# A change to a kernel

A Trainium2 kernel in raw Bass. Each change is traced through the code before it is run; then its result is given, and at the end why.

## The inputs

From the reference program:

~~~python
D_MODEL = 1024
BATCH = 1
SEQ = 512
DEPTH = 2
DEC_BATCH = 8
DEC_SEQ = 1
PAST_LEN = 1024
PAGE_SIZE = 128
N_MIXERS = 2
N_NSA_LAYERS = (DEPTH + 1) // 2
N_SSM_LAYERS = DEPTH // 2
N_HEADS = 16
HEAD_DIM = 64
N_KV_HEADS = 4
GROUP = N_HEADS // N_KV_HEADS
CMP_BLOCK = 32
CMP_STRIDE = 16
CMP_RATIO = CMP_BLOCK // CMP_STRIDE
SEL_BLOCK = 64
TOP_N = 16
WINDOW = 512
Q_CHUNK = 64
ROPE_THETA = 10000.0
Q_W = N_HEADS * HEAD_DIM
KV_W = N_KV_HEADS * HEAD_DIM
IN_W = Q_W + 6 * KV_W + 3 * N_HEADS
SSM_GROUP = 16
SSM_GROUPS = D_MODEL // SSM_GROUP
SSM_STATE = 64
D_FF = 4 * D_MODEL
EPS = 1e-6
NEG = -1e30
FORCE = 1e9
kernel_name = 'nsa_s5_hybrid_decoder_step'
~~~

The reference program's inputs, by name, type and shape:

~~~text
x_prompt: float32 [1, 512, 1024]
x_sample: float32 [8, 1, 1024]
cache_kv_cmp: float32 [1, 80, 128, 2, 4, 64]
cache_kv_sel: float32 [1, 80, 128, 2, 4, 64]
cache_kv_win: float32 [1, 8, 512, 2, 4, 64]
state_ssm: float32 [1, 8, 2, 64, 64]
page_table: int32 [8, 8]
norm_g: float32 [2, 4, 1024]
mlp_w1: float32 [2, 1024, 4096]
mlp_w2: float32 [2, 4096, 1024]
nsa_w_in: float32 [1, 1024, 2608]
nsa_w_o: float32 [1, 1024, 1024]
nsa_cmp_w1: float32 [1, 2, 2048, 64]
nsa_cmp_w2: float32 [1, 2, 64, 64]
nsa_cmp_pe: float32 [1, 2, 32, 64]
s5_a_re: float32 [1, 64, 64]
s5_a_im: float32 [1, 64, 64]
s5_log_dt: float32 [1, 64]
s5_b_re: float32 [1, 64, 64, 16]
s5_b_im: float32 [1, 64, 64, 16]
s5_c_re: float32 [1, 64, 16, 64]
s5_c_im: float32 [1, 64, 16, 64]
s5_d: float32 [1, 1024]
s5_w_glu: float32 [1, 1024, 1024]
s5_b_glu: float32 [1, 1024]
~~~

## The kernel

This version passes the check below. Parts that the changes do not touch are left out, as marked.

~~~python
from contextlib import ExitStack, contextmanager
import numpy as np
import concourse.bass as bass
from concourse import mybir
F32 = mybir.dt.float32
I32 = mybir.dt.int32
ACT = mybir.ActivationFunctionType
ALU = mybir.AluOpType
AX = mybir.AxisListType
P = 128
D = 1024
SEQ = 512
NB = 8
T = SEQ + NB
HALF = T // 2
KD = D // P
QT = SEQ // P
DFF = 4 * D
KF = DFF // P
# ... lines 20 to 71 left out
class Core:
    def __init__(self, nc, ctx, dram):
        self.nc, self.ctx, self.dram, self.sems = nc, ctx, dram, []
        self.psum = ctx.enter_context(nc.psum_tensor("psum", [P, 8, 512], F32))
    def buf(self, name, shape, dt=F32, ctx=None):
# ... lines 77 to 93 left out
CK = 8
NG = 512
MF = D // P
# ... lines 97 to 99 left out
PASSES = 3
KC = CK // 2
def stage_out_mlp(c, layer, w_mix, x, y, places, first, tables):
    nc, ps = c.nc, c.psum
    A_FILLS = 2 * MF
    GROUPS_U = DFF // NG
    PAIRS = 2 * (GROUPS_U - 1)
    MOVED = PAIRS - 3
    NCHUNK = KF // CK
    STEPS = PASSES * NCHUNK
    LAST = MF - 2
# ... lines 111 to 119 left out
    filled, up_done, step_done, last_filled = (c.sem(f"{name}_{s}") for s in ("bank_filled", "up_product_done", "down_product_done", "last_bank_filled"))
# ... lines 121 to 123 left out
    p1_kept, down_joined, y_scaled = c.sem(f"{name}_down_product_kept"), c.sem(f"{name}_down_products_joined"), c.sem(f"{name}_y_scaled")
    squared, added, summed, rooted, recip, scaled, joined, h_squared, h_added = (
        {r: c.sem(f"{name}_{r}_{s}") for r in ("mix", "down")}
        for s in ("squared", "added", "summed", "rooted", "recip", "scaled", "joined", "h_squared", "h_added"))
    h_summed = c.sem(f"{name}_h_summed")
    t_moved = c.sem(f"{name}_up_t_moved")
    x_ready, h_taken, h_read = c.sem(f"{name}_x_ready"), c.sem(f"{name}_h_taken"), c.sem(f"{name}_h_read")
    h_recip = c.sem(f"{name}_h_recip")
    def cols(h):
        return slice(h * HALF, (h + 1) * HALF)
    def gain(which, k):
        at = (layer * 4 + which) * KD + k
        return c.g_cols[:, at:at + 1]
    hid = c.place(f"{name}_hidden", [P, KF, T], places["hidden"])
    w = [first_w, c.place(f"{name}_w1", [P, CK, NG], places["w1"])]
    temps = places["temps"]
    tmp = c.place(f"{name}_tmp", [P, 4, HALF], temps)
    sq, hsq, acc, hacc, rs, hrs = (c.place(f"{name}_{n}", [P, 2, HALF], temps + (4 + 2 * i) * HALF * 4)
                                   for i, n in enumerate(("sq", "hsq", "acc", "hacc", "rs", "hrs")))
    c.hacc = hacc
    ssm = Ssm(c, tables, joined["down"], h_squared["down"], y_scaled, rooted["down"])
# ... lines 145 to 149 left out
              x[:].rearrange("p k t -> p (k t)").rearrange("p (i k t) -> p i k t", i=4, k=KC)]
    p1_up, u2_up, u3_up, u4_up = sq[:, 0], hsq[:, 0], hsq[:, 1], hacc[:, 0]
    t_up = (hacc[:, 1], sq[:, 1], acc[:, 0], acc[:, 1])
# ... lines 153 to 160 stand in the diff
        return w[(3 + q // 2) % 2], at, NG // 2 + at
    def down_slot(d):
        at = d % 2 * (NG // 2)
# ... lines 164 to 166 left out
    def x_sum(q, i, k):
# ... lines 168 to 170 left out
            return late_t[0][:, i * KC + k]
        if i == 2:
            return late_t[1][:, k]
# ... lines 174 to 180 stand in the diff
            stored = 0
            for j in range(1, 2 + GROUPS_U):
                if 2 <= j < 5:
                    sp.wait_ge(filled, 8 * (j - 1))
                elif j >= 5:
# ... lines 186 to 191 left out
                for n in range(2 * j - 4, 2 * j - 2) if j >= 2 else ():
                    b, half = divmod(n, 2)
                    rows = slice(0, WIN // 2) if half == 0 else slice(WIN // 2, WIN - 1)
# ... lines 195 to 199 left out
            for d in range(STEPS + NCHUNK):
# ... lines 201 to 204 left out
                elif d >= 4:
                    sp.wait_ge(step_done, 7 * (d - 4) + 5)
                    sp.wait_ge(w_sums, 4 * (PAIRS + d - 3))
                r, chunk = divmod(d, NCHUNK)
                wt, at, _ = down_slot(d)
                sp.dma_start(wt[:, :, at:at + 2 * P], down_w[:, chunk * CK:(chunk + 1) * CK, r * 2 * P:(r + 1) * 2 * P]).then_inc(d_landed[d % 4], 16)
                if 4 <= d < 4 + L:
                    tables.sp_spread_k(sp, d - 4)
            sp.wait_ge(step_done, 7 * STEPS)
            ssm.sp_states(sp)
# ... lines 215 to 221 stand in the diff
        def _(pe):
            def start_bank(n):
                if 8 <= n < A_FILLS + 8:
# ... lines 225 to 229 left out
            def product(n, s, k, src, kk, last):
                h, m = n % 8 // 4, n % 4
                if kk == 0:
                    start_bank(n)
                mm = nc.tensor.matmul(ps[:, n % 8, 0:HALF], w[s][:, k, m * P:(m + 1) * P], src[:, kk, cols(h)],
                                      start=(kk == 0), stop=(kk == last))
                if kk == last:
                    mm.then_inc(filled, 1)
            def sum_squares(r, h, n):
                pe.wait_ge(added[r], n)
                nc.tensor.matmul(ps[:, SUM_BANKS[r][h], 0:HALF], c.ones[:], acc[:, h], start=True, stop=True).then_inc(summed[r], 1)
            def sum_h_squares(h):
                pe.wait_ge(h_added["mix"], KD * (h + 1))
                nc.tensor.matmul(ps[:, H_BANKS[h], 0:HALF], c.ones[:], hacc[:, h], start=True, stop=True).then_inc(h_summed, 1)
# ... lines 244 to 263 left out
            for h in range(2):
                for k in range(KD):
                    pe.wait_ge(x_ready, h * KD + k + 1)
# ... lines 267 to 275 left out
            for q in range(PAIRS):
                wt, lo, hi = up_slot(q)
# ... lines 278 to 330 left out
            def first_use(r, e):
# ... lines 332 to 336 left out
                else:
                    pe.wait_ge(down_joined, 7 * (r - 1) + e)
            for st in range(STEPS):
                wt, lo, hi = down_slot(st)
# ... lines 341 to 349 left out
                elif fresh:
                    pe.wait_ge(p1_kept, r)
                part(B1, lambda k: wt[:, k, lo:lo + P], lambda k: hid[:, k0 + k, cols(0)], fresh, ends, step_done)
                if fresh:
                    first_use(r, 1)
                part(B2, lambda k: wt[:, KC + k, lo:lo + P], lambda k: hid[:, k0 + KC + k, cols(0)], fresh, ends, step_done)
# ... lines 356 to 368 left out
                part(B4, lambda k: wt[:, KC + k, hi:hi + P], lambda k: t[:, 3, k], fresh, ends, step_done)
                if fresh:
                    first_use(r, 6)
                part(B5, lambda k: s[:, 0, k], lambda k: t[:, 0, k], fresh, ends, step_done)
                pe.wait_ge(w_sums, ws + 4)
# ... lines 374 to 407 stand in the diff
            def square(r, n, src):
                if n >= 2:
                    act.wait_ge(added[r], n - 1)
                nc.scalar.activation(sq[:, n % 2], src, ACT.Square).then_inc(squared[r], 1)
# ... lines 412 to 414 left out
                square("mix", n, bank)
                nc.scalar.copy(y[:, n // 8 * 4 + n % 4, cols(n % 8 // 4)], bank).then_inc(mix_kept, 1)
            def square_y(n):
# ... lines 418 to 431 stand in the diff
            def relu(i, src):
                if i >= 4:
                    act.wait_ge(hid_done, i - 3)
                nc.scalar.activation(tmp[:, i % 4], src, ACT.Relu).then_inc(relued, 1)
            def hide(i, tile, h):
                act.wait_ge(relued, i + 1)
                nc.scalar.activation(hid[:, tile, cols(h)], tmp[:, i % 4], ACT.Square).then_inc(hid_done, 1)
# ... lines 439 to 443 left out
            root("mix", 0)
            keep_mix(13)
            feed("mix", 0, 0, 3)
            keep_mix(14)
            feed("mix", 0, 3, 5)
            keep_mix(15)
            feed("mix", 0, 5, 6)
            root("mix", 1)
            feed("mix", 0, 6, 8)
            feed("mix", 1, 0, 8)
# ... lines 454 to 459 left out
            for q in range(PAIRS):
# ... lines 461 to 465 left out
                for e in range(4):
# ... lines 467 to 471 left out
                    elif e == 3:
# ... lines 473 to 484 left out
            for r in range(PASSES):
                act.wait_ge(step_done, 7 * (NCHUNK * r + NCHUNK - 1) + 1)
                if r:
                    act.wait_ge(down_joined, 7 * (r - 1) + 2)
# ... lines 489 to 501 stand in the diff
            ve = nc.vector
            def add(r, n, h):
                dve.wait_ge(squared[r], n + 1)
                if n == (0, 4 if r == "mix" else 2)[h]:
                    ve.tensor_copy(acc[:, h], sq[:, n % 2]).then_inc(added[r], 1)
                else:
                    dve.wait_ge(added[r], n)
                    ve.tensor_add(acc[:, h], acc[:, h], sq[:, n % 2]).then_inc(added[r], 1)
            def add_mix(n):
                add("mix", n, n % 8 // 4)
            def add_down(n):
                add("down", n, n % 4 // 2)
            def inverse(r, h):
                dve.wait_ge(rooted[r], h + 1)
                ve.reciprocal(rs[:, h], rs[:, h]).then_inc(recip[r], 1)
                dve.wait_ge(recip[r], h + 1)
            def h_square_read(h):
                dve.wait_ge(h_summed, h + 1)
                ve.tensor_scalar(hrs[:, h], ps[:, H_BANKS[h], 0:HALF], EPS, None, ALU.add).then_inc(h_read, 1)
            def h_square_inverse(h):
                dve.wait_ge(h_read, h + 1)
                ve.reciprocal(hrs[:, h], hrs[:, h]).then_inc(h_recip, 1)
# ... lines 524 to 536 stand in the diff
                            ve.tensor_copy(hacc[:, h], hsq[:, k % 2]).then_inc(h_added[r], 1)
                        else:
                            dve.wait_ge(h_added[r], h * KD + k)
                            ve.tensor_add(hacc[:, h], hacc[:, h], hsq[:, k % 2]).then_inc(h_added[r], 1)
            def weight_sum(i, e):
                s = sums_of(i)
                wt, lo, hi = up_slot(i) if i < PAIRS else down_slot(i - PAIRS)
                a11, a12 = wt[:, 0:KC, lo:lo + P], wt[:, KC:CK, lo:lo + P]
                a21, a22 = wt[:, 0:KC, hi:hi + P], wt[:, KC:CK, hi:hi + P]
# ... lines 546 to 553 left out
                elif i >= PAIRS + 2:
# ... lines 555 to 557 left out
                elif e == 1:
                    ve.tensor_add(s[:, 0], a21, a22).then_inc(w_sums, 1)
                elif e == 2:
# ... lines 561 to 565 left out
            def first_x_sums(t, src, k0, sem):
                ve.tensor_sub(t[:, 0], src[:, k0:k0 + KC, cols(1)], src[:, k0:k0 + KC, cols(0)]).then_inc(sem, 1)
                ve.tensor_sub(t[:, 2], src[:, k0 + KC:k0 + CK, cols(1)], src[:, k0:k0 + KC, cols(1)]).then_inc(sem, 1)
            def next_x_sums(t, src, k0, sem, n):
                dve.wait_ge(sem, n + 1)
                ve.tensor_sub(t[:, 1], src[:, k0 + KC:k0 + CK, cols(1)], t[:, 0]).then_inc(sem, 1)
                dve.wait_ge(sem, n + 3)
                ve.tensor_sub(t[:, 3], src[:, k0 + KC:k0 + CK, cols(0)], t[:, 1]).then_inc(sem, 1)
# ... lines 574 to 605 left out
            dve.wait_ge(x_ready, 2 * KD)
# ... lines 607 to 641 left out
            for s in range(STEPS):
                r, chunk = divmod(s, NCHUNK)
                done = 7 * s
                def joined_product(dst, bank, kept, n, at):
                    dve.wait_ge(step_done, done + at)
                    if n:
                        dve.wait_ge(down_joined, 7 * r + n)
                    ve.tensor_add(dst, ps[:, bank, 0:HALF], kept).then_inc(down_joined, 1)
                def scale_y(n, after):
                    tile, h = y_tile(n)
                    dve.wait_ge(down_joined, after)
                    ve.tensor_mul(y[:, tile, cols(h)], y[:, tile, cols(h)], hrs[:, h]).then_inc(y_scaled, 1)
                ends = chunk == NCHUNK - 1
# ... lines 655 to 670 left out
                if ends:
                    joined_product(y[:, hi, cols(0)], B4, u3_down, 3, 5)
                    joined_product(y[:, hi, cols(1)], B5, u3_down, 4, 6)
                    joined_product(u4_down, B5, u2_down, 5, 6)
                    joined_product(y[:, lo, cols(1)], B3, u4_down, 6, 7)
                    for i, after in enumerate((1, 4, 5, 7)):
# ... lines 677 to 701 stand in the diff
            tables.pool(pool, lambda eng: eng.wait_ge(x_ready, 2 * KD), lambda eng: eng.wait_ge(step_done, 7 * STEPS))
            ssm.pool(pool)
def stage_glu_mlp(c, layer, w_mix, x, y, places, first, bias):
    nc, ps = c.nc, c.psum
    A_FILLS = 2 * MF
    GROUPS_U = DFF // NG
    PAIRS = 2 * (GROUPS_U - 1)
    NCHUNK = KF // CK
    STEPS = PASSES * NCHUNK
    LAST = MF - 2
# ... lines 712 to 717 left out
    filled, up_done, step_done, last_filled = (c.sem(f"{name}_{s}") for s in ("bank_filled", "up_product_done", "down_product_done", "last_bank_filled"))
# ... lines 719 to 722 left out
    p1_kept, down_joined, last_kept = c.sem(f"{name}_down_product_kept"), c.sem(f"{name}_down_products_joined"), c.sem(f"{name}_last_kept")
    squared, added, summed, rooted, recip, scaled, joined = (
        {r: c.sem(f"{name}_{r}_{s}") for r in ("mix", "down")}
        for s in ("squared", "added", "summed", "rooted", "recip", "scaled", "joined"))
    x_ready = c.sem(f"{name}_x_ready")
    h_squared, h_added, h_summed, h_rooted, h_recip = (
        c.sem(f"{name}_{s}") for s in ("h_squared", "h_added", "h_summed", "h_rooted", "h_recip"))
    y_turned, act_kept, rows_done, y_gained, y_written = (c.sem(f"{name}_y_{s}") for s in ("turned", "kept_act", "rows_done", "gained", "written"))
    def cols(h):
        return slice(h * HALF, (h + 1) * HALF)
    def tokens(buf, which):
        return buf[:].rearrange("p h t -> p (h t)")[:, which]
    def width(part):
        return PARTS[part].stop - PARTS[part].start
    def gain(which, k):
        at = (layer * 4 + which) * KD + k
        return c.g_cols[:, at:at + 1]
    hid = c.place(f"{name}_hidden", [P, KF, T], places["hidden"])
# ... lines 741 to 743 left out
    sq, hsq, acc, hacc, rs, hrs = (c.place(f"{name}_{n}", [P, 2, HALF], temps + (4 + 2 * i) * HALF * 4)
                                   for i, n in enumerate(("sq", "hsq", "acc", "hacc", "rs", "hrs")))
    sums = c.place(f"{name}_w_sums", [P, 2, 4, KC, P], places["sums"])
# ... lines 747 to 753 left out
    PARTS = [slice(HALF, T), slice(P, HALF), slice(0, P)]
    LAST_BANKS = [(0, 1), (2, 6), (4, 5)]
    SUM_BANKS = {"mix": (0, 4), "down": (7, 7, 7)}
    ROW_BANKS = {"h0": (3, 5), 3: (0, 1), 4: (3, 2), 2: (0, 1), 1: (3, 6), 0: (2, 4)}
    def up_slot(q):
        at = q % 2 * P
        return w[(3 + q // 2) % 2], at, NG // 2 + at
    def down_slot(d):
        at = d % 2 * (NG // 2)
# ... lines 763 to 766 left out
    with nc.Block() as block:
        @block.sync
        def _(sp):
# ... lines 770 to 777 left out
            for d in range(STEPS + NCHUNK):
# ... lines 779 to 786 left out
                wt, at, _ = down_slot(d)
                sp.dma_start(wt[:, :, at:at + 2 * P], down_w[:, chunk * CK:(chunk + 1) * CK, r * 2 * P:(r + 1) * 2 * P]).then_inc(d_landed[d % 4], 16)
# ... lines 789 to 792 left out
            for kk in range(2):
                sp.wait_ge(rows_done, kk + 1)
# ... lines 795 to 798 left out
        def _(pe):
# ... lines 800 to 812 left out
            def sum_squares(r, h, n):
                pe.wait_ge(added[r], n)
                nc.tensor.matmul(ps[:, SUM_BANKS[r][h], 0:HALF], c.ones[:], acc[:, h], start=True, stop=True).then_inc(summed[r], 1)
            def sum_h_squares(h, bank):
                pe.wait_ge(h_added, KD * (h + 1))
                nc.tensor.matmul(ps[:, bank, 0:HALF], c.ones[:], hacc[:, h], start=True, stop=True).then_inc(h_summed, 1)
# ... lines 819 to 837 left out
            for h in range(2):
                for k in range(KD):
                    pe.wait_ge(x_ready, h * KD + k + 1)
# ... lines 841 to 849 left out
            for q in range(PAIRS):
                wt, lo, hi = up_slot(q)
# ... lines 852 to 890 left out
            for st in range(STEPS):
                wt, lo, hi = down_slot(st)
# ... lines 893 to 927 left out
            def last_products(part, m, chunk):
                wt, lo, hi = down_slot(STEPS + chunk)
                at = (lo, hi)[m]
                for k in range(CK):
                    kk = chunk * CK + k
                    mm = nc.tensor.matmul(ps[:, LAST_BANKS[part][m], 0:width(part)], wt[:, k, at:at + P], hid[:, kk, PARTS[part]],
                                          start=(kk == 0), stop=(kk == KF - 1))
                if chunk == NCHUNK - 1:
                    mm.then_inc(last_filled, 1)
            def sum_part(part, n):
                pe.wait_ge(added["down"], n)
                nc.tensor.matmul(ps[:, SUM_BANKS["down"][part], 0:width(part)], c.ones[:], tokens(acc, PARTS[part]),
                                 start=True, stop=True).then_inc(summed["down"], 1)
# ... lines 941 to 948 left out
            pe.wait_ge(p1_kept, PASSES)
            for chunk in range(NCHUNK):
# ... lines 951 to 953 left out
                if chunk == 0:
                    pe.wait_ge(down_joined, 7 * (PASSES - 1) + 1)
                last_products(0, 1, chunk)
            pe.wait_ge(down_joined, 7 * PASSES)
# ... lines 958 to 964 left out
            for chunk in range(NCHUNK):
                last_products(2, 0, chunk)
                if chunk == 0:
                    pe.wait_ge(rooted["down"], 1)
                    sum_part(1, 2 * LAST + 4)
                if chunk == 1:
                    pe.wait_ge(joined["down"], KD)
# ... lines 972 to 976 left out
            for chunk in range(NCHUNK):
                last_products(2, 1, chunk)
                if chunk == 1:
                    pe.wait_ge(joined["down"], 2 * KD)
                    pe.wait_ge(act_kept, 4)
                    turn_rows(c.hT, ROW_BANKS[2], 2)
                if chunk == 2:
# ... lines 984 to 986 left out
                    pe.wait_ge(y_gained, LAST)
# ... lines 988 to 994 left out
            pe.wait_ge(rooted["down"], 2)
            nc.tensor.matmul(total, acc[:, 0, 0:P], c.ones[:, 0:NB], start=True, stop=False)
            pe.wait_ge(squared["down"], 2 * LAST + 5)
            nc.tensor.matmul(total, sq[:, 0, 0:P], c.ones[:, 0:NB], start=False, stop=False)
            pe.wait_ge(squared["down"], 2 * LAST + 6)
            nc.tensor.matmul(total, sq[:, 1, 0:P], c.ones[:, 0:NB], start=False, stop=True).then_inc(summed["down"], 1)
# ... lines 1001 to 1003 left out
        def _(act):
# ... lines 1005 to 1016 left out
            def square_last(part, m):
                n = 2 * (LAST + part) + m
                act.wait_ge(last_filled, 2 * part + m + 1)
                act.wait_ge(added["down"], n - 1)
                nc.scalar.activation(sq[:, n % 2, 0:width(part)], ps[:, LAST_BANKS[part][m], 0:width(part)], ACT.Square).then_inc(squared["down"], 1)
            def keep_last(part, m):
                square_last(part, m)
                nc.scalar.copy(y[:, LAST + m, PARTS[part]], ps[:, LAST_BANKS[part][m], 0:width(part)]).then_inc(last_kept, 1)
# ... lines 1025 to 1027 left out
            def root_down(part):
                act.wait_ge(summed["down"], part + 1)
                nc.scalar.activation(tokens(rs, PARTS[part]), ps[:, SUM_BANKS["down"][part], 0:width(part)], ACT.Sqrt,
                                     bias=c.eps[:]).then_inc(rooted["down"], 1)
# ... lines 1032 to 1038 left out
            def root(r, h):
                act.wait_ge(summed[r], h + 1)
                nc.scalar.activation(rs[:, h], ps[:, SUM_BANKS[r][h], 0:HALF], ACT.Sqrt, bias=c.eps[:]).then_inc(rooted[r], 1)
# ... lines 1042 to 1044 left out
            def feed(h, k0, k1):
                for k in range(k0, k1):
                    act.wait_ge(joined["mix"], h * KD + k + 1)
                    nc.scalar.mul(x[:, k, cols(h)], c.hT[:, k, cols(h)], gain(2, k)).then_inc(x_ready, 1)
                    if h * KD + k >= 2:
                        act.wait_ge(h_added, h * KD + k - 1)
                    nc.scalar.activation(hsq[:, k % 2], c.hT[:, k, cols(h)], ACT.Square).then_inc(h_squared, 1)
# ... lines 1052 to 1109 left out
        def _(dve):
# ... lines 1111 to 1123 left out
            def add_down(n):
                add("down", n, n % 4 // 2)
            def inverse(r, h):
                dve.wait_ge(rooted[r], h + 1)
                ve.reciprocal(rs[:, h], rs[:, h]).then_inc(recip[r], 1)
                dve.wait_ge(recip[r], h + 1)
# ... lines 1130 to 1133 left out
            def join(r, h, s0, s1):
                for s in range(s0, s1):
                    if s < KD:
                        ve.scalar_tensor_tensor(y[:, s, cols(h)], y[:, s, cols(h)], gain(1, s), rs[:, h],
                                                ALU.mult, ALU.mult).then_inc(scaled[r], 1)
                    if 1 <= s <= KD:
                        k = s - 1
                        dve.wait_ge(scaled[r], h * KD + k + 1)
                        ve.tensor_add(c.hT[:, k, cols(h)], c.hT[:, k, cols(h)], y[:, k, cols(h)]).then_inc(joined[r], 1)
                    if s >= 3:
                        k = s - 3
                        dve.wait_ge(h_squared, h * KD + k + 1)
                        if k == 0:
                            ve.tensor_copy(hacc[:, h], hsq[:, k % 2]).then_inc(h_added, 1)
                        else:
                            dve.wait_ge(h_added, h * KD + k)
                            ve.tensor_add(hacc[:, h], hacc[:, h], hsq[:, k % 2]).then_inc(h_added, 1)
            def add_last(part, m):
                n = 2 * (LAST + part) + m
                dve.wait_ge(squared["down"], n + 1)
                dve.wait_ge(added["down"], n)
                ve.tensor_add(tokens(acc, PARTS[part]), tokens(acc, PARTS[part]), sq[:, n % 2, 0:width(part)]).then_inc(added["down"], 1)
            def join_last(part):
                where, factor = PARTS[part], tokens(rs, PARTS[part])
# ... lines 1158 to 1167 left out
                        dve.wait_ge(scaled["down"], part * KD + tile)
                        ve.tensor_add(c.hT[:, tile - 1, where], c.hT[:, tile - 1, where], y[:, tile - 1, where]).then_inc(joined["down"], 1)
# ... lines 1170 to 1186 left out
            def weight_sums(i, half):
                s = sums[:, i % 2]
                wt, lo, hi = up_slot(i) if i < PAIRS else down_slot(i - PAIRS)
# ... lines 1190 to 1313 left out
def stage_project(c):
    nc, ps = c.nc, c.psum
# ... lines 1316 to 1321 left out
    squared, rooted, inverse, diag_made, spread, rs_kept = (c.sem(f"x_{n}") for n in ("squared", "rooted", "inverse", "diag_made", "spread", "rs_kept"))
# ... lines 1323 to 1343 left out
    with ExitStack() as mine:
# ... lines 1345 to 1352 left out
        rs = old[:, 0:T]
# ... lines 1354 to 1373 left out
        with nc.Block() as block:
# ... lines 1375 to 1427 left out
            def _(pe):
# ... lines 1429 to 1440 left out
                for i in range(2 * (QT + 1)):
                    t, kk = i // 2, i % 2
# ... lines 1443 to 1541 left out
            def _(act):
                act.wait_ge(preset, 2)
                for i in range(2 * (QT + 1)):
                    t, kk = i // 2, i % 2
# ... lines 1546 to 1577 left out
            def _(dve):
# ... lines 1579 to 1590 left out
                for i in range(2 * (QT + 1)):
                    t, kk = i // 2, i % 2
# ... lines 1593 to 1716 left out
def stage_compress(c, cache):
    nc, ps = c.nc, c.psum
# ... lines 1719 to 1722 left out
    turned, kept, summed = c.sem("cmp_turned"), [c.sem("cmp_kept_dve"), c.sem("cmp_kept_act")], c.sem("cmp_summed")
    shifted, added, gelued = c.sem("cmp_shifted"), c.sem("cmp_added"), c.sem("cmp_gelued")
# ... lines 1725 to 1727 left out
    with ExitStack() as mine:
        xt = c.buf("cmp_xt", [P, 2, STRIDE, 2 * P], ctx=mine)
        PE0 = 2 * NSUBP
        bias = c.buf("cmp_bias", [P, 2, 2], ctx=mine)
# ... lines 1732 to 1933 left out
def stage_prompt_attention(c, cache):
    nc, ps = c.nc, c.psum
    NU = NH // 2 * 2 * QT
    LAG, LAG_PV = 4, 6
    PR = 5
# ... lines 1939 to 1943 left out
    scored, lowered, exped, recip = (c.sem(f"att_{x}") for x in ("scored", "lowered", "exped", "recip"))
    scaled, turned = ([c.sem(f"att_{x}_{par}") for par in ("even", "odd")] for x in ("scaled", "turned"))
    kept = [c.sem(f"att_kept_{half}") for half in ("first", "second")]
    o_filled, o_kept = c.sem("att_o_filled"), c.sem("att_o_kept")
    with ExitStack() as mine:
# ... lines 1949 to 1974 left out
        with nc.Block() as block:
# ... lines 1976 to 2143 left out
            def _(act):
# ... lines 2145 to 2159 left out
                for n in range(NU + LAG_PV + 1):
                    if LAG <= n < NU + LAG:
                        keep_second(n - LAG)
                    if n < NU:
                        hp, kind, i = unit(n)
                        w = (i + 1) * P
                        for par in range(2):
                            act.wait_ge(lowered, 2 * n + par + 1)
                            nc.scalar.activation(pr[:, n % PR, par, 0:w], pr[:, n % PR, par, 0:w], ACT.Exp, scale=-1.0,
                                                 bias=low[:, n % PR, par:par + 1], accum_out=tot[:, n % PR, par:par + 1]).then_inc(exped, 1)
# ... lines 2170 to 2229 left out
    nc, ps = c.nc, c.psum
# ... lines 2231 to 2238 left out
        for which, src in enumerate((c.qT, c.qrT)):
# ... lines 2240 to 2249 left out
        for which in range(2):
# ... lines 2251 to 2260 left out
class SampleCache:
    PARTS = (2, 0, 1)
# ... lines 2263 to 2267 left out
        self.k_landed = [[[c.sem(f"sa_k_landed_{j}_{part}_{e}") for e in ("sp", "pool")] for part in range(3)] for j in range(2)]
# ... lines 2269 to 2279 left out
        at = 16 * {(0, 1): 0, (1, 2): 1, (1, 0): 2, (1, 1): 3}[j, part] + 4 * q
        return self.more[:, at:at + 4]
    def v_slots(self, b, n):
        region, at = divmod(b * NC_S + 4 * n, 16)
# ... lines 2284 to 2291 left out
        at = b * NPAGE + j
# ... lines 2293 to 2330 left out
def stage_sample_attention(c, cache):
    nc, ps = c.nc, c.psum
    PARTS = cache.PARTS
# ... lines 2334 to 2634 left out
class SsmTables:
    def __init__(self, c):
        nc = c.nc
        self.c, at = c, c.place
# ... lines 2639 to 2664 left out
        self.gain = at("sd_gain", [P, D], 124416)
# ... lines 2666 to 2680 left out
    def sp_start(self, sp):
# ... lines 2682 to 2692 left out
        sp.dma_start(self.gain[:], norm.to_broadcast([P, D])).then_inc(self.b_loaded, 16)
# ... lines 2694 to 2723 left out
        at = (L - 1 - t) * CH
# ... lines 2725 to 2733 left out
        c, nc, ps = self.c, self.c.nc, self.c.psum
# ... lines 2735 to 2741 left out
        c, nc, ps = self.c, self.c.nc, self.c.psum
# ... lines 2743 to 2772 left out
        nc, ps = self.c.nc, self.c.psum
# ... lines 2774 to 2784 left out
        nc, ps = self.c.nc, self.c.psum
# ... lines 2786 to 2792 left out
        nc, ps = self.c.nc, self.c.psum
# ... lines 2794 to 2805 left out
        c, ve = self.c, self.c.nc.vector
# ... lines 2807 to 2888 left out
        c, ve = self.c, self.c.nc.gpsimd
# ... lines 2890 to 2971 left out
class Ssm:
    def __init__(self, c, tables, joined, h_squared, y_scaled, rooted):
        at = c.place
        self.c, self.tables, self.joined, self.h_squared, self.y_scaled, self.rooted = c, tables, joined, h_squared, y_scaled, rooted
        self.state_in, self.state_turned, self.state_kept, self.cleared, self.strip_ready = (c.sem(f"ss_{x}") for x in ("state_in", "state_turned", "state_kept", "cleared", "strip_ready"))
        self.h_added, self.h_summed, self.h_rooted, self.h_masked, self.x_turned = (c.sem(f"ss_{x}") for x in ("h_added", "h_summed", "h_rooted", "h_masked", "x_turned"))
# ... lines 2978 to 2981 left out
        self.h_late, self.h_ready, self.fin_kept = c.sem("ss_h_late"), c.sem("ss_h_ready"), c.sem("ss_last_kept")
        self.hxs = c.vt_all[:].rearrange("p k i q x -> p k (i q x)")[:, :, 0:2 * QK * (YCOLS + 1)].rearrange("p k (i q x) -> p k i q x", i=2, q=QK)
        self.ut = at("ut", [P, G, XCOLS], 0)
        self.tz = at("tz", [P, G, LC], 53248)
# ... lines 2986 to 2992 stand in the diff
        self.rs = at("ss_rs", [P, NCH + 2 * NB], 148480)
        self.h0 = at("ss_h0", [P, 2, GP, NB], 148992)
# ... lines 2995 to 3019 left out
    def pe(self, pe):
        c, nc, ps, ut, z, tz = self.c, self.c.nc, self.c.psum, self.ut, self.z, self.tz
        U = 0
        Z = (2, 4, 2, 6, 4, 2, 6, 6)
        S = (6, 4, 2, 6, 4, 2, 6, 6)
        Y = (0, 0, 0, 2, 0, 2, 0, 2)
# ... lines 3026 to 3038 stand in the diff
                    pe.wait_ge(self.z_kept, 2 * n - 1 + b)
                for t in range(4):
                    nc.tensor.transpose(ps[0:NCH, U + b, t * P:(t + 1) * P], tokens[:, b * 4 + t], c.ident[:])
                edge = slice(0, P) if b == 0 else slice(3 * P, 4 * P)
                nc.tensor.matmul(ps[NCH:YCOLS, U + b, edge], c.hT[:, k, SEQ:T], c.ident[:], start=True, stop=True,
                                 tile_position=(0, NCH)).then_inc(self.x_turned, 1)
        def turn_z(k):
# ... lines 3046 to 3048 left out
            elif k == 2:
                pe.wait_ge(self.ut_kept, 1)
            elif k == 7:
# ... lines 3052 to 3056 left out
        def sum_squares():
            pe.wait_ge(self.strip_ready, 1)
            pe.wait_ge(self.h_ready, 1)
            tokens = c.hacc[:].rearrange("p h t -> p (h t)")
            for t in range(L):
                nc.tensor.matmul(ps[:, 6, 0:NCH], self.strip[:, (L - 1 - t) * CH:(L - 1 - t) * CH + P],
                                 tokens[:, 0:SEQ].rearrange("p (n t) -> p t n", t=L)[:, t], start=(t == 0), stop=(t == L - 1))
            for i, t in enumerate((L - 1, 0)):
                mm = nc.tensor.matmul(ps[:, 6, NCH + i * NB:NCH + (i + 1) * NB], self.strip[:, (L - 1 - t) * CH:(L - 1 - t) * CH + P],
                                      tokens[:, SEQ:T], start=True, stop=True)
            mm.then_inc(self.h_summed, 1)
# ... lines 3068 to 3170 left out
        for k in range(4, KD):
# ... lines 3172 to 3177 left out
            elif k == 6:
# ... lines 3179 to 3181 left out
    def act(self, act):
        c, nc, ps = self.c, self.c.nc, self.c.psum
        def keep_z(k, b):
            act.wait_ge(self.x_turned, 2 * self.turns.index(k) + b + 1)
            if k >= 4 and b == 0:
                act.wait_ge(self.z_turned, (6, 8, 2, 4)[k - 4])
# ... lines 3188 to 3197 stand in the diff
            for w in range(2 if k < KD - 1 else 1):
                act.wait_ge(self.y_done, 2 * k + w + 1)
                nc.scalar.copy(self.yz[0:YCOLS, k % 2, :, :, w].rearrange("p t q c -> p q t c"),
                               ps[0:YCOLS, (0, 0, 0, 2, 0, 2, 0, 2)[k] + w, :].rearrange("p (q t c) -> p q t c", q=QK, c=CH)).then_inc(self.y_kept, 1)
        def gelu(k):
            y = c.xT[:, k, 0:SEQ].rearrange("p (n t) -> p t n", t=L)
            for b in range(2):
                act.wait_ge(self.y_turned, 2 * k + b + 1)
                out = ps[:, 4 + b, 0:4 * YCOLS].rearrange("p (t x) -> p t x", t=4)
                if b == 0:
                    nc.scalar.activation(c.xT[:, k, SEQ:T], out[:, 0, 0:NB], ACT.Gelu_apprx_tanh)
# ... lines 3209 to 3217 left out
        nc.scalar.mul(rows[:, :, 0], c.rho[:], 0.0)
# ... lines 3219 to 3238 left out
        nc.scalar.activation(self.rs[:], ps[:, 6, 0:NCH + 2 * NB], ACT.Sqrt, bias=c.eps[:]).then_inc(self.h_rooted, 1)
# ... lines 3240 to 3254 left out
    def dve_clear(self, dve):
        dve.wait_ge(self.y_scaled, 2 * (MF - 2) + 2)
        self.c.nc.vector.memset(self.c.psum[NCH:YCOLS, 0:2, :], 0.0).then_inc(self.cleared, 1)
    def dve(self, dve):
        c, nc, ps, rot, rs = self.c, self.c.nc, self.c.psum, self.c.rot, self.rs
        t2, xs = self.t2, self.xs
        Z = (2, 4, 2, 6, 4, 2, 6, 6)
        S = (6, 4, 2, 6, 4, 2, 6, 6)
        def four(x):
            return x.rearrange("p (q s) -> p q s", q=QK)
        def keep_ut(k):
# ... lines 3266 to 3270 left out
            nc.vector.tensor_mul(u[:, :, 0:NB].rearrange("p (b g) x -> p b g x", b=2), src[:, :, :, NCH:],
                                 rs[:, YCOLS:].unsqueeze(1).unsqueeze(1).to_broadcast([P, 2, 4, NB])).then_inc(self.ut_kept, 1)
# ... lines 3273 to 3286 left out
        def scan(k):
# ... lines 3288 to 3297 left out
            dve.wait_ge(self.x_mixed, 6 * k + 6)
            for i in range(2):
                ins = nc.vector.tensor_tensor_scan(self.gs[:, k % 2, i, :], self.rt[:, k], packed[:, i], 0.0, ALU.mult, ALU.add)
# ... lines 3301 to 3313 stand in the diff
        nc.vector.reciprocal(rs[:], rs[:]).then_inc(self.h_masked, 1)
        dve.wait_ge(self.h_masked, 3)
        for i in range(2):
            at = slice(NCH + i * NB, NCH + (i + 1) * NB)
            nc.vector.tensor_scalar(rs[:, at], rs[:, at], self.mask[:, i:i + 1], None, ALU.mult).then_inc(self.h_masked, 1)
# ... lines 3319 to 3331 left out
    def pool(self, pool):
        c, nc, rot, gs, b2, h0, xs = self.c, self.c.nc, self.c.rot, self.gs, self.b2, self.h0, self.xs
        ve = nc.gpsimd
        link = Chain(c, pool, "ss_pool_link")
        def four(x):
# ... lines 3337 to 3345 stand in the diff
        pool.wait_ge(self.state_kept, 1)
        ta, tb = (gs[:, 0, i].rearrange("p (q b) -> p q b", b=NB) for i in range(2))
        def wide(i):
# ... lines 3349 to 3355 left out
        for k in range(KD):
            qs, g, h = slice(k * QK, (k + 1) * QK), gs[:, k % 2], self.hx(k)
# ... lines 3358 to 3381 left out
        c.cols = c.buf("cols", [P, KD])
        c.g_cols = c.buf("g_cols", [P, 8 * KD])
        c.ones = c.buf("ones", [P, P])
        c.eps = c.buf("eps", [P, 1])
        c.hT = c.buf("hT", [P, KD, T])
# ... lines 3387 to 3431 left out
~~~

## The check

Each version is built for the chip and then run in the instruction-level simulator with its race detector on. The run must end, and the outputs must be finite and agree with the reference within bounds. A version can fail by a data race, a semaphore race, a deadlock, NaN or inf, wrong values, a read of memory that it has not written, or a refusal by the build. The simulator fills memory that was never written with NaN and refuses most reads of bytes that still belong to an earlier tile.

## Change 1, to the kernel above

~~~diff
--- before.py
+++ after.py
@@ -153,8 +153,9 @@
     p1_down, u2_down, u3_down, u4_down = hsq[:, 0], hsq[:, 1], hacc[:, 0], hacc[:, 1]
     U1, U2, U7, U6, U4, U5, U3 = 0, 1, 2, 3, 0, 1, 2
     B1, B2, B7, B6, B4, B5, B3 = 0, 1, 2, 6, 4, 5, 3
-    LAST_BANKS = {(0, 0): 0, (0, 1): 1, (1, 0): 2, (1, 1): 6}
-    SUM_BANKS = {"mix": (0, 4), "down": (7, 4)}
+    RUNS = [slice(HALF, T), slice(P, HALF), slice(0, P)]
+    LAST_BANKS = [(0, 1), (3, 5), (2, 6)]
+    SUM_BANKS = {"mix": (0, 4), "down": (7, 7, 4)}
     H_BANKS = (5, 0)
     def up_slot(q):
         at = q % 2 * P
@@ -174,7 +175,11 @@
         return late_t[2][:, k] if k < KC - 1 else late_t[3][:, 0]
     def y_tile(n):
         r, i = divmod(n, 4)
-        return 2 * r + ((0, 1, 1, 0) if r < PASSES else (0, 1, 0, 1))[i], i // 2
+        return 2 * r + (0, 1, 1, 0)[i], i // 2
+    def of_run(buf, run):
+        return buf[:].rearrange("p h t -> p (h t)")[:, RUNS[run]]
+    def width(run):
+        return RUNS[run].stop - RUNS[run].start
     with nc.Block() as block:
         @block.sync
         def _(sp):
@@ -215,7 +220,7 @@
             for i, (k0, k1) in enumerate(((0, 3), (3, 7), (7, 8))):
                 sp.wait_ge(h_taken, 1 + i)
                 tables.sp_vt_in(sp, k0, k1)
-            sp.wait_ge(last_filled, 4)
+            sp.wait_ge(last_filled, 6)
             ssm.sp(sp)
             sp.wait_ge(win_moved, 16 * 2 * NB)
         @block.tensor
@@ -374,34 +379,41 @@
                 if fresh:
                     first_use(r, 7)
                 part(B3, lambda k: s[:, 3, k], lambda k: hid[:, k0 + KC + k, cols(1)], fresh, ends, step_done)
-            def last_product(h, m, chunk, k):
+            def last_products(run, m, chunk):
                 wt, lo, hi = down_slot(STEPS + chunk)
                 at = (lo, hi)[m]
-                kk = chunk * CK + k
-                mm = nc.tensor.matmul(ps[:, LAST_BANKS[h, m], 0:HALF], wt[:, k, at:at + P], hid[:, kk, cols(h)],
-                                      start=(kk == 0), stop=(kk == KF - 1))
-                if kk == KF - 1:
+                for k in range(CK):
+                    kk = chunk * CK + k
+                    mm = nc.tensor.matmul(ps[:, LAST_BANKS[run][m], 0:width(run)], wt[:, k, at:at + P], hid[:, kk, RUNS[run]],
+                                          start=(kk == 0), stop=(kk == KF - 1))
+                if chunk == NCHUNK - 1:
                     mm.then_inc(last_filled, 1)
-                return mm
+                elif run == 2 and m == 1:
+                    mm.then_inc(h_taken, 1)
+            def sum_run(run):
+                pe.wait_ge(added["down"], 2 * (LAST + run) + 2)
+                nc.tensor.matmul(ps[:, SUM_BANKS["down"][run], 0:width(run)], c.ones[:], of_run(acc, run), start=True, stop=True).then_inc(summed["down"], 1)
             pe.wait_ge(p1_kept, PASSES)
             for chunk in range(NCHUNK):
                 d = STEPS + chunk
                 pe.wait_ge(d_landed[d % 4], 16 * (d // 4 + 1))
-                for m in range(2):
-                    if chunk == 0 and m == 1:
-                        pe.wait_ge(down_joined, 7 * (PASSES - 1) + 1)
-                    for k in range(CK):
-                        last_product(0, m, chunk, k)
+                last_products(0, 0, chunk)
+                if chunk == 0:
+                    pe.wait_ge(down_joined, 7 * (PASSES - 1) + 1)
+                last_products(0, 1, chunk)
             pe.wait_ge(down_joined, 7 * PASSES)
             for m in range(2):
                 for chunk in range(NCHUNK):
-                    for k in range(CK):
-                        mm = last_product(1, m, chunk, k)
-                    if m == 1 and chunk < NCHUNK - 1:
-                        mm.then_inc(h_taken, 1)
+                    last_products(1, m, chunk)
                     if m == 0 and chunk == 0:
-                        sum_squares("down", 0, 2 * MF - 2)
-            sum_squares("down", 1, 2 * MF)
+                        sum_run(0)
+            for chunk in range(NCHUNK):
+                for m in range(2):
+                    last_products(2, m, chunk)
+                if chunk == 0:
+                    pe.wait_ge(rooted["down"], 1)
+                    sum_run(1)
+            sum_run(2)
             ssm.pe(pe)
         @block.scalar
         def _(act):
@@ -418,14 +430,27 @@
                 tile, h = y_tile(n)
                 act.wait_ge(y_scaled, n + 1)
                 square("down", n, y[:, tile, cols(h)])
+            def square_last(run, m):
+                n = 2 * (LAST + run) + m
+                act.wait_ge(y_scaled, n + 1)
+                act.wait_ge(added["down"], n - 1)
+                nc.scalar.activation(sq[:, n % 2, 0:width(run)], y[:, LAST + m, RUNS[run]], ACT.Square).then_inc(squared["down"], 1)
+            def root_run(run):
+                act.wait_ge(summed["down"], run + 1)
+                nc.scalar.activation(of_run(rs, run), ps[:, SUM_BANKS["down"][run], 0:width(run)], ACT.Sqrt, bias=c.eps[:]).then_inc(rooted["down"], 1)
+            def square_run(run):
+                for k in range(KD):
+                    act.wait_ge(joined["down"], run * KD + k + 1)
+                    if run * KD + k >= 2:
+                        act.wait_ge(h_added["down"], run * KD + k - 1)
+                    nc.scalar.activation(hsq[:, k % 2, 0:width(run)], c.hT[:, k, RUNS[run]], ACT.Square).then_inc(h_squared["down"], 1)
             def root(r, h):
                 act.wait_ge(summed[r], h + 1)
                 nc.scalar.activation(rs[:, h], ps[:, SUM_BANKS[r][h], 0:HALF], ACT.Sqrt, bias=c.eps[:]).then_inc(rooted[r], 1)
             def feed(r, h, k0, k1):
                 for k in range(k0, k1):
                     act.wait_ge(joined[r], h * KD + k + 1)
-                    if r == "mix":
-                        nc.scalar.mul(x[:, k, cols(h)], c.hT[:, k, cols(h)], gain(2, k)).then_inc(x_ready, 1)
+                    nc.scalar.mul(x[:, k, cols(h)], c.hT[:, k, cols(h)], gain(2, k)).then_inc(x_ready, 1)
                     if h * KD + k >= 2:
                         act.wait_ge(h_added[r], h * KD + k - 1)
                     nc.scalar.activation(hsq[:, k % 2], c.hT[:, k, cols(h)], ACT.Square).then_inc(h_squared[r], 1)
@@ -489,13 +514,12 @@
                 nc.scalar.copy(p1_down, ps[:, B1, 0:HALF]).then_inc(p1_kept, 1)
                 for i in range(4):
                     square_y(4 * r + i)
-            square_y(2 * LAST)
-            square_y(2 * LAST + 1)
-            root("down", 0)
-            feed("down", 0, 0, 8)
-            square_y(2 * LAST + 2)
-            square_y(2 * LAST + 3)
-            root("down", 1)
+            for run in range(3):
+                for m in range(2):
+                    square_last(run, m)
+                root_run(run)
+                if run < 2:
+                    square_run(run)
             ssm.act(act)
         @block.vector
         def _(dve):
@@ -524,13 +548,13 @@
             def join(r, h, s0, s1):
                 for s in range(s0, s1):
                     if s < KD:
-                        ve.scalar_tensor_tensor(y[:, s, cols(h)], y[:, s, cols(h)], gain(1 if r == "mix" else 3, s), rs[:, h],
+                        ve.scalar_tensor_tensor(y[:, s, cols(h)], y[:, s, cols(h)], gain(1, s), rs[:, h],
                                                 ALU.mult, ALU.mult).then_inc(scaled[r], 1)
                     if 1 <= s <= KD:
                         k = s - 1
                         dve.wait_ge(scaled[r], h * KD + k + 1)
                         ve.tensor_add(c.hT[:, k, cols(h)], c.hT[:, k, cols(h)], y[:, k, cols(h)]).then_inc(joined[r], 1)
-                    if s >= 3 and (r, h) != ("down", 1):
+                    if s >= 3:
                         k = s - 3
                         dve.wait_ge(h_squared[r], h * KD + k + 1)
                         if k == 0:
@@ -677,25 +701,42 @@
                         scale_y(4 * r + i, 7 * r + after)
                     for i in range(4):
                         add_down(4 * r + i)
-            def keep_last(h, m):
-                dve.wait_ge(last_filled, 2 * h + m + 1)
-                ve.tensor_mul(y[:, LAST + m, cols(h)], ps[:, LAST_BANKS[h, m], 0:HALF], hrs[:, h]).then_inc(y_scaled, 1)
+            def keep_last(run, m):
+                dve.wait_ge(last_filled, 2 * run + m + 1)
+                ve.tensor_mul(y[:, LAST + m, RUNS[run]], ps[:, LAST_BANKS[run][m], 0:width(run)], of_run(hrs, run)).then_inc(y_scaled, 1)
+            def add_last(run, m):
+                n = 2 * (LAST + run) + m
+                dve.wait_ge(squared["down"], n + 1)
+                dve.wait_ge(added["down"], n)
+                ve.tensor_add(of_run(acc, run), of_run(acc, run), sq[:, n % 2, 0:width(run)]).then_inc(added["down"], 1)
+            def join_run(run):
+                factor, sums, where = of_run(rs, run), of_run(hacc, run), RUNS[run]
+                dve.wait_ge(rooted["down"], run + 1)
+                ve.reciprocal(factor, factor).then_inc(recip["down"], 1)
+                dve.wait_ge(recip["down"], run + 1)
+                dve.wait_ge(y_scaled, 2 * (LAST + run) + 2)
+                for s in range(KD + (3 if run < 2 else 1)):
+                    if s < KD:
+                        ve.scalar_tensor_tensor(y[:, s, where], y[:, s, where], gain(3, s), factor, ALU.mult, ALU.mult).then_inc(scaled["down"], 1)
+                    if 1 <= s <= KD:
+                        dve.wait_ge(scaled["down"], run * KD + s)
+                        ve.tensor_add(c.hT[:, s - 1, where], c.hT[:, s - 1, where], y[:, s - 1, where]).then_inc(joined["down"], 1)
+                    if s >= 3 and run < 2:
+                        k = s - 3
+                        dve.wait_ge(h_squared["down"], run * KD + k + 1)
+                        if k:
+                            dve.wait_ge(h_added["down"], run * KD + k)
+                            ve.tensor_add(sums, sums, hsq[:, k % 2, 0:width(run)]).then_inc(h_added["down"], 1)
+                        else:
+                            ve.tensor_copy(sums, hsq[:, k % 2, 0:width(run)]).then_inc(h_added["down"], 1)
             dve.wait_ge(down_joined, 7 * PASSES)
-            keep_last(0, 0)
-            keep_last(0, 1)
-            for n in (2 * LAST, 2 * LAST + 1):
-                add_down(n)
-            inverse("down", 0)
-            dve.wait_ge(y_scaled, 2 * LAST + 2)
-            join("down", 0, 0, KD + 3)
-            keep_last(1, 0)
-            add_down(2 * LAST + 2)
-            ssm.dve_clear(dve)
-            keep_last(1, 1)
-            add_down(2 * LAST + 3)
-            inverse("down", 1)
-            dve.wait_ge(y_scaled, 2 * LAST + 4)
-            join("down", 1, 0, KD + 1)
+            for run in range(3):
+                for m in range(2):
+                    keep_last(run, m)
+                    add_last(run, m)
+                if run == 1:
+                    ssm.dve_clear(dve)
+                join_run(run)
             ssm.dve(dve)
         @block.gpsimd
         def _(pool):
@@ -2986,7 +3027,7 @@
         z, early_y = at("ss_z", [P, 2, 8, L, CH], 118784), at("ss_z_more", [P, 2, 8, L, CH], 153984)
         self.z = [z[:, 0], z[:, 1], early_y[:, 0], early_y[:, 1], early_y[:, 0], early_y[:, 1], z[:, 0], z[:, 1]]
         self.turns = (0, 1, 2, 3, 6, 7, 4, 5)
-        self.squares = at("ss_squares", [P, 6, HALF], 103744)
+        self.squares = at("ss_squares", [P, 6, P], 103744)
         self.srow = at("ss_state_rows", [GP, 2 * NB, P], 143360)
         self.gs = at("ss_g", [P, 2, 2, QK * NCH], 143360)
         self.b2 = at("ss_b2", [P, QK * NCH], 147456)
@@ -3026,13 +3067,13 @@
         TURN = 4
         def turn_states():
             pe.wait_ge(self.state_in, 16)
-            pe.wait_ge(self.rooted, 1)
+            pe.wait_ge(self.rooted, 2)
             for r in range(2 * NB):
                 mm = nc.tensor.transpose(ps[:, 7, r * GP:(r + 1) * GP], self.srow[:, r, :], c.ident[0:GP, 0:GP])
             mm.then_inc(self.state_turned, 1)
         def turn_u(k):
             n = self.turns.index(k)
-            pe.wait_ge(self.joined, KD + k + 1)
+            pe.wait_ge(self.joined, 2 * KD + k + 1)
             tokens = c.hT[:, k, 0:SEQ].rearrange("p (n t) -> p t n", t=L)
             for b in range(2):
                 if n >= 1:
@@ -3188,10 +3229,10 @@
             nc.scalar.copy(self.z[k][0:YCOLS, :, b * 4:b * 4 + 4].rearrange("p g t c -> p t g c"),
                            ps[0:YCOLS, b, :].rearrange("p (t g c) -> p t g c", t=4, c=CH)).then_inc(self.z_kept, 1)
         def square(k):
-            act.wait_ge(self.joined, KD + k + 1)
+            act.wait_ge(self.joined, 2 * KD + k + 1)
             if k >= 6:
                 act.wait_ge(self.h_added, 1)
-            nc.scalar.activation(self.squares[:, k % 6], c.hT[:, k, HALF:], ACT.Square).then_inc(self.h_squared, 1)
+            nc.scalar.activation(self.squares[:, k % 6], c.hT[:, k, 0:P], ACT.Square).then_inc(self.h_squared, 1)
         def keep_y(k):
             if k >= 2:
                 act.wait_ge(self.y_turned, 2 * k - 2)
@@ -3301,13 +3342,13 @@
             ins.then_inc(self.scanned, 1)
         late = self.squares[:, 5]
         for n, k in enumerate((6, 7)):
-            dve.wait_ge(self.h_squared, KD + k + 1)
+            dve.wait_ge(self.h_squared, 2 * KD + k + 1)
             if n:
                 dve.wait_ge(self.h_late, n)
             nc.vector.tensor_add(late, late, self.squares[:, k % 6]).then_inc(self.h_late, 1)
         dve.wait_ge(self.h_added, 4)
         dve.wait_ge(self.h_late, 2)
-        nc.vector.tensor_add(c.hacc[:, 1], c.hacc[:, 1], late).then_inc(self.h_ready, 1)
+        nc.vector.tensor_add(c.hacc[:, 0, 0:P], c.hacc[:, 0, 0:P], late).then_inc(self.h_ready, 1)
         for i, at in enumerate((P - CH, 0)):
             nc.vector.tensor_reduce(self.mask[:, i:i + 1], c.ident[:, at:at + CH], AX.X, ALU.add).then_inc(self.h_masked, 1)
         dve.wait_ge(self.h_rooted, 1)
@@ -3337,9 +3378,9 @@
             return x.rearrange("p (q s) -> p q s", q=QK)
         link(ve.memset(self.strip[:], 0.0))
         ve.memset(self.strip[:, (L - 1) * CH:L * CH], 1.0 / D).then_inc(self.strip_ready, 1)
-        hacc = c.hacc[:, 1]
+        hacc = c.hacc[:, 0, 0:P]
         for k in range(1, 5):
-            pool.wait_ge(self.h_squared, KD + k + 1)
+            pool.wait_ge(self.h_squared, 2 * KD + k + 1)
             if k >= 2:
                 pool.wait_ge(self.h_added, k - 1)
             ve.tensor_add(hacc, self.squares[:, 0] if k == 1 else hacc, self.squares[:, k]).then_inc(self.h_added, 1)
~~~

### Trace

1. The diff, in order.
- Constants: `RUNS` (260:520, 128:260, 0:128), `LAST_BANKS` (0,1),(3,5),(2,6), down sums in banks 7,7,4.
- `y_tile` loses its late case; `of_run` and `width` are added.
- SP waits `last_filled` 6 instead of 4.
- PE: `last_products`, `sum_run`, three runs; `h_taken` moves to run 2.
- ACT: `square_last`, `root_run`, `square_run`; `feed` loses its "down" case.
- DVE: `join` is for mix only; `keep_last`, `add_last`, `join_run` are per run.
- Ssm: `squares` becomes 128 wide; waits on `rooted`, `joined` and `h_squared` shift; run 2's sums go to `hacc[:, 0, 0:P]`.

2. Numbers: T=520, HALF=260, LAST=6, NCHUNK=4, STEPS=12, KD=8. The run widths are 260, 132 and 128, and their union is 0:520. No run straddles column 260, so `of_run(acc, 1)` is `acc[:, 0, 128:260]`. The same rearrange form stands in `stage_glu_mlp` as `tokens`. Each matmul output is at most 260 fp32 columns, within one bank.

3. PSUM in the last products. Run 0 takes bank 0 after `p1_kept` reaches PASSES and bank 1 after `down_joined` 15, the old guards. Are banks 3 and 5 free for run 1? They are B3 and B5, and PE first waits `down_joined` 7*PASSES = 21. The final join, `joined_product(y[:, lo, cols(1)], B3, u4_down, 6, 7)`, is increment 21. Banks 2 and 6 (B7, B6) lie behind the same wait. In run 2 the chunk loop is outside `m`, but the two open groups lie in different banks, so neither start flag clears the other's bits.

4. Bank 7 twice. `sum_run(0)` fills it and ACT reads it in `root_run(0)`. PE then waits `rooted["down"]` 1 before `sum_run(1)`. `turn_states` writes bank 7 next and now waits `self.rooted` 2, ACT's second read. `sum_run(2)` goes to bank 4, old B4, already joined. Its reader `root_run(2)` precedes every run-2 `joined` value, and `turn_u` waits for 17 or more before the Z turns that follow it. No engine pair meets in a bank here.

5. Clear of banks 0 and 1. `dve_clear` waits `y_scaled` 14: 12 from `scale_y` and 2 from run 0. Both readers, `keep_last(0, m)`, are then complete; PE is at banks 3, 5, 2, 6, 7 or 4, and `square_last` reads `y` in SBUF. That is sound.

6. Squares by hand. Run 0, m=0: n=12. DVE `keep_last` waits `last_filled` 1 and raises `y_scaled` to 13. ACT waits `y_scaled` 13 and `added` 11, so slot 0's reader, add n=10, has finished; `squared` becomes 13. `add_last` waits `squared` 13 and `added` 12. Middle trip, run 1, m=0: n=14, `last_filled` 3, `y_scaled` 15, `added` 13. Last, run 2, m=1: n=17, `last_filled` 6, `y_scaled` 18, `added` 16 on ACT. `sum_run` waits `added` 14, 16, 18, the totals.
 Does a later `add_last` write `acc` while PE still reads it? The three column slices are disjoint.

7. `join_run`. `rs` slices are rooted by ACT, inverted in place, and awaited through `recip` run+1. Could `y` be scaled while ACT still squares it? `rooted` follows `summed`, `added` and `squared`, so no. In run 1 at s=1, the add waits `scaled` 9, the count after tile 0. `scaled` reaches 16 and 24 at the ends.
 The scalar operand is `gain(3, s)`, a [P,1] column, and the tensors are in SBUF: legal. `hrs` was already read whole by `scale_y` on this queue.

8. `hsq` and `hacc`. In `square_run(0)`, the first write to `hsq[:, 0]` waits `joined` 1, after DVE has passed `down_joined` 21, so `u2_down` and `p1_down` are dead. In run 1, k=0 waits `h_added` 7: run 0's k=6, the last reader of slot 0, made that seventh increment. k=1 waits 8, the slot-1 reader. DVE waits `h_squared` 9 for run 1, k=0. Run 0 sums into `hacc[:, 1]` and run 1 into `hacc[:, 0, 128:260]`, each begun by `tensor_copy`.

9. Run 2's hidden-state squares in Ssm. ACT's `square(k)` waits `joined` 17+k and raises `h_squared` to 17+k. Pool's first add waits 18, when `squares` 0 and 1 both exist, and writes `hacc[:, 0, 0:P]`, whose old tenant `u3_down` is dead. Slots 0 and 1 are rewritten for k=6, 7 only after `self.h_added` 1. Pool adds k up to 4 and DVE adds 5, 6, 7 through `late` (slot 5), waiting 23 and 24. `h_ready` follows `h_added` 4 and `h_late` 2, so all of 0:520 is written before PE's `sum_squares`. The narrower `squares` stays inside its old 6240 bytes at 3072 bytes.

10. `turn_u` reads all of `hT[:, k]`. Waiting `joined` 17+k covers run 2's tile k and, as one DVE stream increments the count, runs 0 and 1 too.

11. SP overwriting `hid`: could `h_taken` now come too early? The increment sits on the last matmul of run 2, m=1, chunk c. Runs 0 and 1 and run 2, m=0 of chunk c were issued before it, and the Trainium skill's TensorE page says MATMULs start and complete in program order. Chunks 0, 1, 2 give three increments, matching waits 1..3. Later chunks still need their own `hid` rows and `lo` and `hi` weights. `vt_all`'s placement is left out; the chunked guard is preserved for `hid`. `last_filled` totals 6, matching SP's new wait.

12. Deadlock. PE's `sum_run(0)`, inside run 1, needs `added` 14, which needs only run 0's products, ACT and DVE. `sum_run(1)` needs `rooted` 1 and `added` 16, with run 1 already filled. DVE stalls in `join_run(0)` on `rooted` 1 and on ACT's `square_run(0)`, which needs `joined` and, from k=2, `h_added` k-1: that is the add for k-2, which DVE issues at s=k+1, before it waits for square k at s=k+3. After ACT's `square_run(1)`, run 2's squares need `y_scaled` 17, which DVE gives once `join_run(1)` ends. In run 2, `join_run` asks no h squares (KD+1 trips) and `ssm.act` supplies them. No cycle appears.

13. Left-out lines of Ssm might hold another wait on `joined` or `rooted` at an old count; none is printed. `feed` and `join` without their "down" cases keep only mix calls in the printed lines.

14. Every traced count and bank closes. The riskiest access is the double use of bank 7, closed by `pe.wait_ge(rooted["down"], 1)` and by `turn_states`' wait of 2. The likely outcome is a pass, the residual risk lying in unseen Ssm waits and placements.

Verdict before the run: it passes the check (chance of passing: 82 in 100).

### Result

The version passed the check. It also gave the right result on a Trainium2 chip.

## Why change 1 passed

A near version failed with a data race:

~~~text
RaceCondition: Single-core race (core 0)
WRITE(tz_8699) without proper synchronization with prior op READ(l0_hidden_8689) which is PE instruction #4070, but this WRITE is only synchronized with PE instructions through #4060. The current op is SDMA packets on HWDGE queue of SP (qSPDynamicHW) engines 0,1,2,3,4,5,6,7,8,9,10,11,12,13,14,15 (#366 on engine 0).
Prior Instruction I-10594 :  PE Matmult out=[dt.float32@psum_set+3072:[[4096, 128], [1, 128]]] in=[dt.float32@l0_hidden_8689_set+13000:[[16640, 128], [1, 128]], dt.float32@l0_w1_8690_set+896:[[4096, 128], [1, 128]]] start_tensor_calc=False stop_tensor_calc=False tile_size=(128, 128) tile_position=(0, 0) 
[cut]
~~~

From that version to this one:

~~~diff
--- before.py
+++ after.py
@@ -221,5 +221,5 @@
                 sp.wait_ge(h_taken, 1 + i)
                 tables.sp_vt_in(sp, k0, k1)
-            sp.wait_ge(last_filled, 4)
+            sp.wait_ge(last_filled, 6)
             ssm.sp(sp)
             sp.wait_ge(win_moved, 16 * 2 * NB)
~~~

The risk lies in SP's overwriting of hidden-layer bytes that PE still reads. `last_products` increments `last_filled` once per run and `m` in chunk 3: three runs of two give 6, and run 2, `m` 1 is last. The kernel before had four groups, so `sp.wait_ge(last_filled, 4)` then meant the end of all products. With three runs, 4 means only that run 1 is finished.

The near version kept 4. Its message names a DMA write to `tz`, on SP's queue, against a PE read of `l0_hidden`. Offset 13000 is 25 × 520, row 25 and so chunk 3, k = 1; PSUM offset 3072 is 6 × 512, bank 6; the width is 128. That is run 2, `m` 1. The PE instruction covered, #4060, is likely the one that raised `h_taken` to 3, at the end of chunk 2: eight matmuls of `m` 0 and two of `m` 1 later stands #4070.

So `sp.wait_ge(h_taken, 1 + i)` covers chunks 0 to 2, and only `sp.wait_ge(last_filled, 6)`, ahead of `ssm.sp(sp)`, covers chunk 3. The Trainium skill's TensorE page says that matmuls complete in program order, so the sixth increment closes every earlier read too. The run on the chip also gave the right result.

The trace in hindsight. Step 11 decided it: three `h_taken` increments for chunks 0 to 2, and a `last_filled` total of 6 equal to SP's new wait. It did not say what that wait of 6 protects, which is chunk 3's hidden rows from the `tz` load; the near version's message supplies that. The result settles step 13's doubt about unseen waits on `joined` and `rooted`, for this version. Step 11's remark on `vt_all` rested on placement lines left out, as does the overlap of `tz` with the hidden layer, which the message shows.

To carry over. When a change splits work into more groups that each increment a semaphore, recount the total and compare it with every wait that meant "all finished", above all one that frees bytes for a DMA to overwrite.
